# A change to a kernel

A Trainium2 kernel in raw Bass. Each change is traced through the code before it is run; then its result is given, and at the end why.

## The inputs

From the reference program:

~~~python
D_MODEL = 1024
BATCH = 1
SEQ = 128
DEPTH = 2
DEC_BATCH = 1
DEC_SEQ = 512
PAST_LEN = 256
GRID_W = 64
HEAD_DIM = 64
W_A = D_MODEL // 4
W_B = D_MODEL // 2
W_C = D_MODEL - W_A - W_B
H_A = W_A // HEAD_DIM
HD_A = HEAD_DIM
RWKV_DECAY_LORA = 64
RWKV_ICLR_LORA = 64
RWKV_GATE_LORA = 128
DECAY_SCALE = 0.606531
H_B = W_B // HEAD_DIM
DV = HEAD_DIM
DK = HEAD_DIM // 2
ROPE_PAIRS = DK // 4
ROPE_BASE = 10000.0
Q_BLOCK = 128
LRU_BW = HEAD_DIM
LRU_BLOCKS = W_C // LRU_BW
CONV_W = 4
CONV_LEFT = 2
LRU_C = 8.0
PEER_HEADS = 8
PEER_N_KEYS = 128
PEER_TOPK = 16
PEER_DQ = 256
N_EXPERTS = PEER_N_KEYS ** 2
PEER_BLOCK = 128
D_IN = 3 * W_A + 3 * W_B + 2 * W_C
SPLIT_POINTS = (W_A, 2 * W_A, 3 * W_A, 3 * W_A + W_B, 3 * W_A + 2 * W_B, 3 * W_A + 3 * W_B, 3 * W_A + 3 * W_B + W_C)
RMS_EPS = 1e-6
GN_EPS = 64e-5
kernel_name = 'hybrid_diffusion_rwkv7_diffattn_rglru_peer_step'
~~~

The reference program's inputs, by name, type and shape:

~~~text
x_prompt: float32 [1, 128, 1024]
x_sample: float32 [1, 512, 1024]
c: float32 [1, 1024]
cache_k: float32 [1, 2, 8, 256, 64]
cache_v: float32 [1, 2, 8, 256, 64]
state_rwkv: float32 [1, 2, 2, 4, 64, 64]
state_lru: float32 [1, 2, 2, 256]
c_ctx: float32 [1024]
mod_w: float32 [2, 1024, 6144]
mod_b: float32 [2, 6144]
norm1_g: float32 [2, 1024]
norm2_g: float32 [2, 1024]
w_in: float32 [2, 1024, 2816]
w_out: float32 [2, 1024, 1024]
rwkv_w0: float32 [2, 2, 256]
rwkv_wA: float32 [2, 2, 1024, 64]
rwkv_wB: float32 [2, 2, 64, 256]
rwkv_a0: float32 [2, 2, 256]
rwkv_aA: float32 [2, 2, 1024, 64]
rwkv_aB: float32 [2, 2, 64, 256]
rwkv_gA: float32 [2, 1024, 128]
rwkv_gB: float32 [2, 128, 256]
rwkv_kk: float32 [2, 256]
rwkv_ka: float32 [2, 256]
rwkv_rk: float32 [2, 4, 64]
rwkv_ln_g: float32 [2, 256]
diff_lq1: float32 [2, 32]
diff_lk1: float32 [2, 32]
diff_lq2: float32 [2, 32]
diff_lk2: float32 [2, 32]
diff_subln_g: float32 [2, 64]
lru_conv_w: float32 [2, 4, 256]
lru_conv_b: float32 [2, 256]
lru_wa: float32 [2, 2, 4, 64, 64]
lru_ba: float32 [2, 2, 256]
lru_wx: float32 [2, 2, 4, 64, 64]
lru_bx: float32 [2, 2, 256]
lru_lambda: float32 [2, 2, 256]
peer_wq: float32 [2, 1024, 2048]
peer_keys: float32 [2, 8, 2, 128, 128]
peer_u: float32 [2, 16384, 1024]
peer_v: float32 [2, 16384, 1024]
final_norm_g: float32 [1024]
~~~

## The kernel

This version passes the check below. Parts that the changes do not touch are left out, as marked.

~~~python
import itertools
from contextlib import ExitStack
import numpy as np
import concourse.bass as bass
from concourse import mybir
F32 = mybir.dt.float32
U32 = mybir.dt.uint32
F32R = mybir.dt.float32r
BF16 = mybir.dt.bfloat16
ALU = mybir.AluOpType
ACT = mybir.ActivationFunctionType
AX = mybir.AxisListType
P = 128
D = 1024
DEPTH = 2
NS = 512
NPR = 128
NT = NS + NPR
TILES = NT // P
PAST = 256
GRID_W = 64
KC = D // P
HD = 64
# ... lines 24 to 30 left out
CH = 64
PH = 8
TOPK = 16
NKEY = 128
# ... lines 35 to 60 left out
        self.eng, self.sem, self.n = eng, sem, 0
# ... lines 62 to 73 left out
        self.nc, self.ctx, self.dram = nc, ctx, dram
        self.sems = []
        self.n = 0
    def sem(self, name):
        s = self.phase.enter_context(self.nc.semaphore(name))
        self.sems.append(s)
        return s
# ... lines 81 to 87 left out
            def _(pool):
                for x in self.gathers:
                    pool.dma_reset(range(x.num, x.num + 1))
                for a in runs:
                    b = a
                    while b in nums:
                        b += 1
                    pool.sem_clear(range(a, b))
        self.phase.close()
    def sb(self, st, name, shape, dt=F32):
        self.n += 1
        return st.enter_context(self.nc.sbuf_tensor(f"{name}_{self.n}", shape, dt))
class LayerVectors:
    def __init__(self, g, l):
        self.g, self.l = g, l
        self.loaded, self.done, self.ex, self.sp, self.lam_exp = (
            g.sem(x) for x in ("vectors_loaded", "lambda_steps", "lambda_exps", "softplus_steps", "lru_lambda_exp"))
# ... lines 105 to 108 left out
    def load(self, sync):
        sync.dma_start(self.g.vec[:, :], self.g.dram["vecs"][self.l]).then_inc(self.loaded, 16)
    def shifts(self, ve):
        g = self.g
        self.c = Counter(ve, self.done)
        ve.wait_ge(self.loaded, 16)
# ... lines 115 to 121 left out
    def exps(self, act):
        g, nc = self.g, self.g.nc
        act.wait_ge(self.loaded, 16)
# ... lines 125 to 129 left out
    def scalars(self, ve):
        g, c, v = self.g, self.c, self.v
        ve.wait_ge(self.ex, 1)
        c.then(ve.tensor_tensor(g.lam[:, 0:1], g.tiny[:, 2:3], g.tiny[:, 3:4], ALU.subtract))
        c.then(ve.tensor_tensor(g.lam[:, 0:1], g.lam[:, 0:1], v("laminit"), ALU.add))
        c.then(ve.tensor_scalar(g.lam[:, 1:2], g.lam[:, 0:1], -1.0, None, ALU.mult))
        c.then(ve.tensor_scalar(g.lam[:, 2:3], v("laminit"), -1.0, 1.0, ALU.mult, ALU.add))
        c.then(ve.tensor_tensor(g.lam[:, 3:4], g.lam[:, 2:3], v("sub"), ALU.mult))
        c.then(ve.tensor_scalar(g.omka[:, :], v("ka"), -1.0, 1.0, ALU.mult, ALU.add))
        ve.wait_ge(self.sp, 1)
        c.then(ve.tensor_scalar(g.nsp[:, :], g.nsp[:, :], -LRU_C, None, ALU.mult))
def split3(pe, out, lhs, rhs, start=True, stop=True):
    pe.matmul(out, lhs[1], rhs[0], start=start, stop=False)
    pe.matmul(out, lhs[0], rhs[1], start=False, stop=False)
# ... lines 144 to 232 stand in the diff
NLATE = NM - NEARLY
MG = 32
MC = P // MG
class Modulation:
    def __init__(self, g, st, weights, out, n, ring, name="mod"):
        self.g, self.weights, self.out, self.n = g, weights, out, n
        self.R = ring
        self.ring = g.sb(st, "mod_ring", [P, ring, MC, MP])
        self.rows = g.sb(st, "mod_rows", [P, 2, MP])
        self.w_in = [g.sem(f"{name}_w_loaded{i}") for i in range(ring)]
        self.used, self.row, self.turned, self.taken = (
            g.sem(f"{name}_{x}") for x in ("halves_used", "row_taken", "transposed", "columns_taken"))
    def load(self, sync, pieces):
        for i in pieces:
            for n in (2 * i, 2 * i + 1):
# ... lines 248 to 250 left out
                sync.dma_start(self.ring[:, n % self.R, :, :], self.weights(i)[:, kc:kc + MC, :]).then_inc(self.w_in[n % self.R], 16)
    def sums(self, pe, i):
        if i >= 2:
            pe.wait_ge(self.row, i - 1)
        for half in range(2):
            n = 2 * i + half
            pe.wait_ge(self.w_in[n % self.R], 16 * (n // self.R + 1))
# ... lines 258 to 261 left out
    def turn(self, pe, i):
        pe.wait_ge(self.row, i + 1)
        if i >= 1:
            pe.wait_ge(self.taken, i)
        for c in range(MP // P):
            mm = pe.matmul(self.g.ps[:, 7, 2 * c:2 * c + 2], self.rows[:, i % 2, c * P:(c + 1) * P], self.g.groups[:, :],
                           start=True, stop=True)
        mm.then_inc(self.turned, 1)
    def take_row(self, act, i):
# ... lines 271 to 273 left out
        self.g.nc.scalar.activation(self.rows[:, i % 2, :], self.g.ps[:, 5 + i % 2, :], ACT.Copy).then_inc(self.row, 1)
# ... lines 275 to 288 left out
def first_mod_stage(g):
    nc, d = g.nc, g.dram
    loaded, silu, padded, grouped = (g.sem(f"cond_{x}") for x in ("loaded", "silu", "padded", "groups_ready"))
# ... lines 292 to 294 left out
        def _(sync):
            sync.dma_start(g.keep[:, :], d["consts"][:, 0:NKEEP]).then_inc(loaded, 16)
            sync.dma_start(g.cond[:, :, :], d["cond"]).then_inc(loaded, 16)
            mod.load(sync, range(DEPTH * NEARLY))
            sync.dma_start(g.xT[:, :, :], d["x"]).then_inc(loaded, 16)
            sync.wait_ge(loaded, 48)
        @block.vector
        def _(ve):
            ve.memset(g.scond[:, :, :], 0.0).then_inc(padded, 1)
            ve.wait_ge(loaded, 32)
            ve.tensor_reduce(g.groups[:, :], g.ident.rearrange("p (j m) -> p m j", m=MG)[:, 0:2, :], AX.X, ALU.add).then_inc(grouped, 1)
        @block.scalar
        def _(act):
            act.wait_ge(loaded, 32)
            act.wait_ge(padded, 1)
            nc.scalar.activation(g.scond[:, :, 0:2], g.cond[:, :, :], ACT.Silu).then_inc(silu, 1)
            for i in range(DEPTH * NEARLY + 1):
                mod.on_scalar(act, i)
        @block.tensor
        def _(pe):
            pe.wait_ge(silu, 1)
            pe.wait_ge(grouped, 1)
            for i in range(DEPTH * NEARLY + 1):
                mod.on_tensor(pe, i)
def mod_shifts(g, c, products, first, n, norm):
    v, ve = g.v, c.eng
    c.then(ve.tensor_tensor(g.modT[:, first:first + n, :], products,
                            v("mod_b", first, first + n).unsqueeze(2).broadcast_to([P, n, 2]), ALU.add))
    i, name, part = norm
    c.then(ve.tensor_scalar(g.gain[:, i, :, :], g.modT[:, part * KC:(part + 1) * KC, :], 1.0, None, ALU.add))
    c.then(ve.tensor_tensor(g.gain[:, i, :, :], g.gain[:, i, :, :], v(name).unsqueeze(2).broadcast_to([P, KC, 2]), ALU.mult))
def norm_programs(g, st, name, out, gain, shift, squares, low=None, kept=None, roots=None, chunks=None):
# ... lines 327 to 331 left out
    raw = (lambda kc: out[:, kc, :]) if low is None else (lambda kc: t[:, kc % 3, :]) if kept is None else (lambda kc: kept[:, kc, :])
    def scalar_first(act):
        for kc in range(KC):
            nc.scalar.activation(squares[:, kc, :], g.xT[:, kc, :], ACT.Square).then_inc(sq_ready, 1)
    def scalar(act):
# ... lines 337 to 340 left out
        for kc in range(KC):
# ... lines 342 to 346 left out
            if low is not None:
                act.wait_ge(normed, 2 * kc + 1)
                nc.scalar.activation(out[:, kc, :], raw(kc), ACT.Copy).then_inc(normed, 1)
    def tensor(pe):
        for kc in range(KC):
# ... lines 352 to 355 left out
    def vector(ve):
        c = Counter(ve, steps)
        ve.wait_ge(sum_ready, KC)
        c.did(ve.tensor_scalar(rs[:, 0, :], g.flat[:, 0:NT], 1.0 / D, RMS_EPS, ALU.mult, ALU.add))
        ve.wait_ge(r_ready, 1)
        def lower(kc):
            ve.wait_ge(normed, 2 * kc + 2)
            ve.tensor_tensor(low[:, kc, :], raw(kc), out[:, kc, :].bitcast(F32), ALU.subtract).then_inc(lowed, 1)
        for kc in range(KC):
            if low is not None and kept is None and kc >= 3:
                ve.wait_ge(lowed, kc - 2)
            ve.tensor_tensor(raw(kc), g.xT[:, kc, :], rs[:, 0, :], ALU.mult).then_inc(scaled, 1)
            if low is not None and kc >= 1:
                lower(kc - 1)
        if low is not None:
# ... lines 371 to 389 stand in the diff
VP = 2 * P
ROPE = 8
class Recurrence:
    GATE_COLUMN = (5, 7, 10, 12)
    SEQS = ((0, NS), (NS, NT))
    def __init__(self, g, st, l):
# ... lines 396 to 401 left out
        self.last = g.sb(st, "last", [P, 2, CC])
# ... lines 403 to 409 left out
    def load(self, sync):
        sync.wait_ge(self.zero, 1)
        for q in range(2):
            for half in range(2):
                sync.dma_start(self.w[half * HD:(half + 1) * HD, q, :, :, half * HD:(half + 1) * HD],
                               self.g.dram["lru_w"][self.l, q, half]).then_inc(self.wl, 16)
    def store(self, sync):
        sync.wait_ge(self.finished, 2 * CC)
        sync.dma_start(self.g.dram["new_lru"][self.l], self.last[:, :, :]).then_inc(self.out_st, 16)
# ... lines 419 to 433 left out
        for u, first in enumerate(self.GATE_COLUMN):
# ... lines 435 to 444 left out
    def on_scalar(self, act, column, taken, vectors):
        nc, v = self.g.nc, self.g.v
        sums = self.g.flat[:, 1024 * PROJ_RING:1024 * PROJ_RING + NT]
# ... lines 448 to 452 left out
        for u, first in enumerate(self.GATE_COLUMN):
# ... lines 454 to 459 left out
        for u, first in enumerate(self.GATE_COLUMN):
# ... lines 461 to 475 left out
    def a_steps_of(self, u, root):
        before = [x for x in range(4) if self.GATE_COLUMN[x] + 1 <= self.GATE_COLUMN[u] + (2 if root else 1)]
# ... lines 478 to 481 left out
        if column in (2, 3):
            ve.wait_ge(taken, column - 1)
            self.convolve(ve, k, column - 2)
        for u, first in enumerate(self.GATE_COLUMN):
# ... lines 486 to 507 left out
        for u, first in enumerate(self.GATE_COLUMN):
# ... lines 509 to 516 left out
def proj_stage(g, l):
    nc, d, R, W = g.nc, g.dram, PROJ_RING, W_RING
    NV = VTOK // VP
    w_in = [g.sem(f"proj_w_loaded{i}") for i in range(W)]
    w_hi, w_lo, ready, taken, steps = (g.sem(f"proj_{x}") for x in ("w_high", "w_low", "sums_ready", "sums_taken", "lru_steps"))
    vt_ready, vt_taken = g.sem("vtok_ready"), g.sem("vtok_taken")
    loaded, rot, cosd, sind, added = (g.sem(f"rope_{x}") for x in ("consts_loaded", "rotated", "cos_done", "sin_done", "added"))
    with ExitStack() as st, nc.Block() as block:
        tmp = g.sb(st, "ropetmp", [P, 2, 2, NS])
        norm = norm_programs(g, st, "norm1", g.h2[0], lambda kc, c: g.gain[:, 0, kc, c:c + 1],
                             lambda kc, c: g.modT[:, kc, c:c + 1], g.proj, low=g.h2[1],
                             chunks=tmp[:, :, :, :].rearrange("p a b n -> p (a b n)")[:, 0:3 * NT].rearrange("p (s n) -> p s n", n=NT))
        raw = g.sb(st, "proj_raw", [P, W, KC, P])
        hi = g.sb(st, "proj_hi", [P, W, KC, P], F32R)
        lo = g.sb(st, "proj_lo", [P, W, KC, P], F32R)
# ... lines 532 to 538 left out
        def weights(n):
            if n < NPROJ:
                return d["w_proj"][l, n]
            i = (n - NPROJ) // 2
            at = i * VP + value_slots(i)[0].index(n % W) * P
            return d["w_v"][l, :, :, at:at + P]
# ... lines 545 to 551 left out
        def _(pool):
            lru.zero_weights(pool)
            pool.wait_ge(loaded, 32)
            pool.wait_ge(taken, NPROJ)
            for c in range(ROPE):
                if c >= 2:
                    pool.wait_ge(added, c - 1)
                pool.tensor_tensor(tmp[:, 0, c % 2, :], g.proj[:, Q0 + c, 0:NS], cs[:, 0, :], ALU.mult).then_inc(cosd, 1)
        @block.sync
        def _(sync):
            vectors.load(sync)
            for n in range(NW):
                if n >= W:
                    sync.wait_ge(w_lo, n - W + 1)
                sync.dma_start(raw[:, n % W, :, :], weights(n)).then_inc(w_in[n % W], 16)
                if n == W - 1:
                    lru.load(sync)
                    at = CI["cos"][0]
                    sync.dma_start(cs[:, :, :], d["consts"][:, at:at + 2 * NS]).then_inc(loaded, 16)
                    sync.dma_start(perm[:, :], d["consts"][:, CI["perm"][0]:CI["perm"][0] + P]).then_inc(loaded, 16)
            lru.store(sync)
        @block.scalar
        def _(act):
            def high(n):
                act.wait_ge(w_in[n % W], 16 * (n // W + 1))
                slot_free(act, n)
                nc.scalar.activation(hi[:, n % W, :, :], raw[:, n % W, :, :], ACT.Copy).then_inc(w_hi, 1)
            norm["scalar_first"](act)
            for n in range(R):
                high(n)
            norm["scalar"](act)
            high(R)
            vectors.exps(act)
            for n in range(NPROJ):
                lru.on_scalar(act, n, taken, vectors)
                high(n + W)
            for n in range(NPROJ + W, NW):
                high(n)
        @block.tensor
        def _(pe):
            norm["tensor"](pe)
            def chunk(n, h, kc):
                w = (hi[:, n % W, kc, :], lo[:, n % W, kc, :])
                return split3(pe, g.ps[:, 2 * (n % R) + h, 0:H2], w, [x[:, kc, h * H2:(h + 1) * H2] for x in g.h2],
                              start=(kc == 0), stop=(kc == KC - 1))
# ... lines 597 to 620 left out
            for i in range(NV):
                pe.wait_ge(w_lo, NPROJ + 2 * i + 2)
                at = value_slots(i)[1]
                for t in range(TILES):
                    n = i * TILES + t
                    bank = n % (2 * R)
# ... lines 627 to 638 left out
        def _(ve):
            k = Counter(ve, steps)
            def low(n):
                ve.wait_ge(w_hi, n + 1)
                ve.tensor_tensor(lo[:, n % W, :, :], raw[:, n % W, :, :], hi[:, n % W, :, :].bitcast(F32), ALU.subtract).then_inc(w_lo, 1)
# ... lines 644 to 677 left out
def head_sums(g, pe, src, ready, done, n_chunks=CA, first_bank=0):
    for c in range(n_chunks):
        pe.wait_ge(ready, c + 1)
        for bank, (a, b) in enumerate(((0, NS), (NS, NT))):
# ... lines 682 to 684 left out
def rwkv_prepare(g, l, keep, mod):
    nc, d, v = g.nc, g.dram, g.v
    ar, gt, pc = keep
    loaded, first, zs, z_tk = (g.sem(f"rwkv_{x}") for x in ("lora_loaded", "lora_in", "lora_summed", "lora_taken"))
# ... lines 689 to 691 left out
    with ExitStack() as st, nc.Block() as block:
# ... lines 693 to 702 left out
        def _(sync):
            sync.dma_start(wb[:, :, :], d["rwkv_B"][l]).then_inc(loaded, 16)
            sync.dma_start(gb[:, :], d["rwkv_gB"][l]).then_inc(loaded, 16)
            sync.dma_start(sc[:, :, :], d["consts"][:, CI["scanF"][0]:CI["scanF"][0] + 2 * NT]).then_inc(loaded, 16)
            mod.load(sync, range(2))
            sync.dma_start(g.kctx[:, :, :], d["cache_k"][l]).then_inc(caches, 16)
            sync.dma_start(g.vctx[:, :, :], d["cache_v"][l]).then_inc(caches, 16)
            mod.load(sync, range(2, MODS_FIRST))
            sync.dma_start(d["new_v"][l], g.vtok[:, TILES - 1, 256:VTOK]).then_inc(out_done, 16)
            sync.dma_start(d["new_k"][l], g.proj[:, B0:B0 + CB, NS:NT]).then_inc(out_done, 16)
            sync.wait_ge(caches, 32)
            sync.wait_ge(out_done, 32)
        @block.tensor
        def _(pe):
            pe.wait_ge(loaded, 48)
            n = 0
            def sums(lhs, rhs):
# ... lines 720 to 857 left out
def attention_parts(slot):
    u, part = divmod(slot, 3)
    parts = ([("scores", u, 0), ("values", u - 3, 0)],
             [("turn", u - 2, 0)],
             [("turn", u - 2, 1)])[part]
    return [(what, i, half) for what, i, half in parts
            if 0 <= i < len(UNITS) and (what != "values" or i % 2 == 1) and (what != "turn" or half < key_halves(i))]
assert PARTS_A_SLOT * len(SLOTS) >= 3 * (len(UNITS) + 3)
def mix_stage(g, l, keep):
    nc, d = g.nc, g.dram
# ... lines 868 to 873 stand in the diff
        g.sem(x) for x in ("scores_ready", "row_max_ready", "exps_ready", "weights_ready", "second_scaled"))
    comb, t_ready = g.sem("probs_combined"), g.sem("probs_transposed")
    pt_ready, o_ready, o_taken = g.sem("probsT_ready"), g.sem("attn_out_ready"), g.sem("attn_out_taken")
    A, B, C, W, S = 0, 1, 2, 3, 4
    OUT = CA * P
    with ExitStack() as st, nc.Block() as block:
        mask = g.sb(st, "mask", [P, 2, 2 * CH])
        low = g.sb(st, "low", [P, 3, CH])
# ... lines 882 to 887 left out
        sz = g.sb(st, "sz", [P, 2, CA, P])
# ... lines 889 to 913 left out
        def half_keys(u, k):
            return slice(k * KH, (k + 1) * KH) if key_halves(u) == 2 else slice(0, P)
        @block.sync
        def _(sync):
            sync.dma_start(mask[:, :, :], d["consts"][:, CI["maskF"][0]:CI["maskF"][0] + 4 * CH]).then_inc(loaded, 16)
            sync.dma_start(low[:, :, :], d["consts"][:, CI["lowF"][0]:CI["lowF"][0] + 3 * CH]).then_inc(loaded, 16)
# ... lines 920 to 926 stand in the diff
                sync.dma_start(d["new_rwkv"][l, h], sz[rows, :, :, h * HD:(h + 1) * HD]).then_inc(stored, 16)
            sync.wait_ge(stored, 32)
        @block.tensor
        def _(pe):
            def bh(dr, c, t):
                return g.proj[:, BH0 + 2 * dr + c, t * P:(t + 1) * P]
            def kh(dr, c, t):
                return g.proj[:, KH0 + 2 * dr + c, t * P:(t + 1) * P]
            def key_pairs(dr, h, t, bank, at):
                rows = slice(h * HD, (h + 1) * HD)
# ... lines 937 to 949 left out
            def hop(name, step, added):
                ts = [tile(step, dr) for dr in range(2)]
                if name == "pairs":
# ... lines 953 to 959 left out
                    key_pairs(0, 0, ts[0], C, 0).then_inc(ready, 1)
# ... lines 961 to 1065 left out
            def turn(u, k):
                pe.wait_ge(comb, u + 1)
                if half_count(u, k) >= 2:
                    pe.wait_ge(pt_ready, half_count(u, k) - 1)
                if u >= 2:
                    pe.wait_ge(o_taken, u // 2)
                keys = half_keys(u, k)
                for j in range((keys.stop - keys.start) // P):
                    at = keys.start + j * P
                    mm = pe.transpose(g.ps[:, W, j * P:(j + 1) * P], pd[:, u % 2, at:at + P], g.ident)
                mm.then_inc(t_ready, 1)
            def values(u):
                _, t = UNITS[u]
                pe.wait_ge(pt_ready, half_count(u, key_halves(u) - 1))
                n = 1 if t == TILES - 1 else (NS + PAST) // P
                for k in range(n):
                    for v in (u - 1, u):
                        h = UNITS[v][0]
                        col = slice(256 + h * HD, 256 + (h + 1) * HD)
                        if t == TILES - 1:
                            vk = g.vtok[:, t, col]
                        elif k < NS // P:
                            vk = g.vtok[:, k, col]
                        else:
                            vk = g.vctx[:, k - NS // P, h * HD:(h + 1) * HD]
                        base = (h % 2) * HD
# ... lines 1092 to 1104 stand in the diff
                elif name == "state0":
                    fill(A)
                nx += name in XSUMS
                na += name.startswith("square")
                for part in range(PARTS_A_SLOT * slot, PARTS_A_SLOT * (slot + 1)):
                    for what, u, k in attention_parts(part):
                        if what == "scores":
# ... lines 1112 to 1114 left out
                        else:
                            turn(u, k)
        @block.scalar
        def _(act):
# ... lines 1119 to 1124 left out
            def scale_second(u):
                act.wait_ge(r_ready, u + 1)
                nc.scalar.activation(flat_probs(u, 1), flat_probs(u, 1), ACT.Copy, scale=sm[:, u % 2, 3:4]).then_inc(scaled, 1)
            def take_turned(u, k):
# ... lines 1129 to 1132 left out
                nc.scalar.activation(pt[:, u % 2, keys], g.ps[:, W, 0:keys.stop - keys.start], ACT.Copy).then_inc(pt_ready, 1)
            def take_keys(n):
                act.wait_ge(bt_ready, n)
                nc.scalar.activation(bt[:, (n - 1) % 2, :, :].rearrange("p i n -> p (i n)"), g.ps[:, (B, C)[n % 2], :], ACT.Copy).then_inc(bt_taken, 1)
            def take(slot, step, name):
                if name.startswith("square"):
                    act.wait_ge(ready, slot + 1)
                    n = int(name[6:])
                    if n == 1:
                        nc.scalar.activation(pw, by_unit(A), ACT.Copy).then_inc(bya, 1)
                        take_keys(2 * step + 2)
                    else:
                        nc.scalar.activation(pwt[:, (n + 1) % 2, :, :], by_unit(C), ACT.Copy).then_inc(bya, 1)
                elif name == "lower":
                    take_keys(2 * step + 1)
                elif name == "inverse":
                    act.wait_ge(tok_ready, step + 1)
                    nc.scalar.activation(tv[:, :, :], g.ps[:, B, :].rearrange("p (i n) -> p i n", i=2), ACT.Copy).then_inc(tok_taken, 1)
            for slot, (step, name) in enumerate(SLOTS):
                take(slot, step, name)
                for virtual in range(PARTS_A_SLOT * slot, PARTS_A_SLOT * (slot + 1)):
                    u, part = divmod(virtual, 3)
# ... lines 1155 to 1162 left out
        def _(ve):
# ... lines 1164 to 1168 left out
            def take(step, name, sums):
# ... lines 1170 to 1189 left out
                elif name in XWITH:
                    ve.wait_ge(xready, sums)
                    ve.tensor_copy(pw.rearrange("p (d h) n -> p d h n", d=2), pair_sums[:, :, :, 0, :]).then_inc(byv, 1)
                    last = ve.tensor_tensor(x.rearrange("p (d h) n -> p d h n", d=2), x.rearrange("p (d h) n -> p d h n", d=2),
# ... lines 1194 to 1198 left out
                elif name == "inverse":
                    last = ve.tensor_tensor(x, x, by_unit(C), ALU.add)
                else:
                    i = int(name[-1])
                    if name.startswith("rhs"):
                        ve.wait_ge(tok_taken, step + 1)
                        last = ve.tensor_tensor(rh[:, :], tv[:, i, :], g.ps[:, A, 0:CA * P], ALU.add)
                    elif name.startswith("sa"):
                        last = ve.tensor_copy(sa[:, :], g.ps[:, B, 0:CA * P])
                    else:
                        o.then(ve.tensor_tensor(szt[:, :, :, :].rearrange("p d c n -> p d (c n)"), sz[:, :, :, :].rearrange("p d c n -> p d (c n)"),
                                                g.ps[:, B:C + 1, 0:CA * P], ALU.add))
                        for dr in range(2):
                            ch = 2 * ts[dr] + half(i, dr)
                            for c in range(CA):
                                last = ve.scalar_tensor_tensor(sz[:, dr, c, :], szt[:, dr, c, :], pc[:, dr, c, ch:ch + 1],
# ... lines 1215 to 1217 left out
                        if i == 1:
                            for dr in range(2):
                                out = g.outT[:, 0:CA, ts[dr] * P:(ts[dr] + 1) * P]
                                o.wait()
                                last = ve.tensor_tensor(out, out, half_bank((A, B)[dr], 1), ALU.add)
# ... lines 1223 to 1228 left out
            def weights(u):
                ve.wait_ge(e_done, 2 * u + 2)
                o.then(ve.reciprocal(sm[:, u % 2, 2:4], sm[:, u % 2, 0:2]))
                ve.tensor_scalar(sm[:, u % 2, 3:4], sm[:, u % 2, 3:4], g.lam[:, 1:2], None, ALU.mult).then_inc(r_ready, 1)
            def combine(u):
# ... lines 1234 to 1236 left out
                n = flat_probs(u, 0)
                ve.scalar_tensor_tensor(pd[:, u % 2, 0:n.shape[-1]], n, sm[:, u % 2, 2:3], flat_probs(u, 1),
                                        ALU.mult, ALU.add).then_inc(comb, 1)
            def out(u):
                h, t = UNITS[u]
                ve.wait_ge(o_ready, u // 2 + 1)
# ... lines 1243 to 1249 stand in the diff
                nx += name in XSUMS
                take(step, name, nx).then_inc(xsum if name in XWITH else byv, 1)
                if step == TILES - 1 and name == "state1":
                    ve.wait_ge(byv, slot + 1)
                    ve.sem_inc(final, 1)
                for virtual in range(PARTS_A_SLOT * slot, PARTS_A_SLOT * (slot + 1)):
                    u, part = divmod(virtual, 3)
                    if part == 0 and 0 <= u - 1 < len(UNITS):
                        weights(u - 1)
                    if part <= 1 and u < len(UNITS):
                        row_max(u, part)
                    if part == 2 and 0 <= u - 1 < len(UNITS):
# ... lines 1262 to 1265 left out
def mix_finish(g, l, keep):
    nc, v = g.nc, g.v
    ar, gt, pc = keep
    sq, sums, taken, logs, roots, bonus, steps, late = (
        g.sem(f"tail_{x}") for x in ("squared", "summed", "taken", "logs", "roots", "bonus_in", "steps", "mod_late_steps"))
    MEANS, SQUARES, BONUS = 0, CA, CA + CB + CA
    with ExitStack() as st, nc.Block() as block:
# ... lines 1273 to 1277 left out
        def _(sync):
            mod.load(sync, range(NLATE - MODS_FIRST))
        @block.tensor
        def _(pe):
            def sum_heads(n, src):
                if n >= 2:
                    pe.wait_ge(taken, n - 1)
                for bank, (a, b) in enumerate(((0, NS), (NS, NT))):
                    mm = pe.matmul(g.ps[:, 2 * (n % 2) + bank, 0:b - a], g.bones, src[:, a:b], start=True, stop=True)
                mm.then_inc(sums, 1)
# ... lines 1288 to 1298 left out
        def _(act):
            for c in range(CB):
                nc.scalar.activation(s[:, c, :], g.outT[:, CA + c, :], ACT.Square).then_inc(sq, 1)
            for c in range(CA):
                act.wait_ge(taken, MEANS + c + 1)
                nc.scalar.activation(s[:, CB + c, :], g.outT[:, c, :], ACT.Square).then_inc(sq, 1)
            for c in range(CB + CA):
                act.wait_ge(taken, SQUARES + c + 1)
                nc.scalar.activation(s[:, c, :], s[:, c, :], ACT.Ln).then_inc(logs, 1)
            for c in range(CB + CA):
                act.wait_ge(logs, c + 1)
                nc.scalar.activation(s[:, c, :], s[:, c, :], ACT.Exp, scale=-0.5).then_inc(roots, 1)
            for i in range(mod.n + 1):
                mod.on_scalar(act, i)
        @block.vector
        def _(ve):
            k = Counter(ve, steps)
            for c in range(CA):
                ve.wait_ge(sums, MEANS + c + 1)
                ve.scalar_tensor_tensor(g.outT[:, c, :], flat(MEANS + c), -1.0 / HD, g.outT[:, c, :], ALU.mult, ALU.add).then_inc(taken, 1)
# ... lines 1319 to 1321 left out
            for c in range(CB + CA):
                ve.wait_ge(sums, SQUARES + c + 1)
                ve.tensor_scalar(s[:, c, :], flat(SQUARES + c), 1.0 / HD, SUB_EPS if c < CB else GN_EPS, ALU.mult, ALU.add).then_inc(taken, 1)
            for c in range(CA):
                ve.wait_ge(sums, BONUS + c + 1)
                ve.tensor_tensor(bo[:, c, :], flat(BONUS + c), g.proj[:, V0 + c, :], ALU.mult).then_inc(taken, 1)
            for c in range(CB):
                ve.wait_ge(roots, c + 1)
                k.did(ve.scalar_tensor_tensor(g.outT[:, CA + c, :], g.outT[:, CA + c, :], g.lam[:, 3:4], s[:, c, :],
                                              ALU.mult, ALU.mult))
            ve.wait_ge(taken, BONUS + CA)
            for c in range(CA):
                ve.wait_ge(roots, CB + c + 1)
                k.did(ve.scalar_tensor_tensor(g.outT[:, c, :], g.outT[:, c, :], v("lng", c, c + 1), s[:, CB + c, :], ALU.mult, ALU.mult))
            k.wait()
            for c in range(CA):
                k.did(ve.tensor_tensor(g.outT[:, c, :], g.outT[:, c, :], bo[:, c, :], ALU.add))
            k.wait()
            for c in range(CA):
                k.did(ve.tensor_tensor(g.outT[:, c, :], g.outT[:, c, :], gt[:, c, :], ALU.mult))
# ... lines 1342 to 1353 stand in the diff
IN_SELECT = 52
U_RING = 4
SPARSE = 2
ND = NT - SPARSE * P
ORDER = [*range(TILES - SPARSE, TILES), *range(TILES - SPARSE)]
class HiddenAhead:
# ... lines 1360 to 1366 left out
    def load(self, sync, n, slot, first=False):
        if not first:
            sync.wait_ge(self.h_ready, n - U_RING + 1)
        sync.dma_start(self.u[:, slot, :, :], self.g.dram["peer_u"][self.l, n]).then_inc(self.u_in[slot], 16)
    def products(self, pe, slot, bank, chunks):
        for kc in chunks:
            mm = pe.matmul(self.g.ps[:, bank, 0:ND], self.u[:, slot, kc, :], self.x[:, kc, 0:ND], start=(kc == 0), stop=(kc == KC - 1))
        return mm
    def hidden(self, pe, n, times, first=False):
# ... lines 1376 to 1382 left out
    def gelu_to_spill(self, act, n, slot, times, first=False):
# ... lines 1384 to 1386 left out
    def spill(self, sync, n, slot):
        sync.wait_ge(self.h_taken, n + 1)
        sync.dma_start(self.g.dram["hidden"][:, bass.ds(n, 1), :], self.hh[:, slot, :].unsqueeze(1)).then_inc(self.spilled[slot], 16)
class Gathered:
    def __init__(self, g, st):
        self.rows = [g.sb(st, "rows", [P, P], U32) for _ in range(SPARSE)]
# ... lines 1393 to 1400 left out
        rows = bass.IndirectOffsetOnAxis(self.rows[x][:, slot:slot + 1], 0)
# ... lines 1402 to 1404 left out
Q_RING = 4
# ... lines 1406 to 1432 left out
def select_stage(g, l, h, v16, i16, sel, hid, own):
    nc, d = g.nc, g.dram
    NC = 2 * PH
    w_in = [g.sem(f"query_w_loaded{i}") for i in range(Q_RING)]
    ready, taken = g.sem("query_sums_ready"), g.sem("query_columns_taken")
# ... lines 1438 to 1452 left out
    with ExitStack() as st, nc.Block() as block:
        norm = norm_programs(g, st, "norm2", h, lambda kc, c: g.gain[:, 1, kc, c:c + 1],
                             lambda kc, c: g.modT[:, 3 * KC + kc, c:c + 1], h, roots=sel[:, 0:2, :])
        raw = g.sb(st, "query_raw", [P, Q_RING, KC, P])
# ... lines 1457 to 1459 left out
        s2 = g.sb(st, "s2", [P, 2, TILES - SPARSE, NKEY])
# ... lines 1461 to 1467 left out
        hi = g.sb(st, "hi", [P, 2, PH, TOPK], U32)
# ... lines 1469 to 1492 left out
        def _(pool):
            pool.wait_ge(listed, 1)
            for m in range(DOTS_AHEAD):
                if m >= SELECT_RING:
                    pool.wait_ge(used, m - SELECT_RING + 1)
                own.gather(pool, d["peer_u_rows"], 0, m, ring[:, m % SELECT_RING, :]).then_inc(row_in[m % SELECT_RING], 16)
        @block.tensor
        def _(pe):
            def chunk(i, kc):
                return pe.matmul(g.ps[:, SUMS + i % 2, 0:width(i)], raw[:, i % Q_RING, kc, :], h[:, kc, tokens_of(i)],
                                 start=(kc == 0), stop=(kc == KC - 1))
            def column(i):
                pe.wait_ge(w_in[i % Q_RING], 16 * (i // Q_RING + 1))
                pe.wait_ge(taken, i - 1)
                for kc in range(KC):
                    mm = chunk(i, kc)
                mm.then_inc(ready, 1)
# ... lines 1510 to 1554 left out
        def _(act):
            def take(i):
                act.wait_ge(ready, i + 1)
                if i >= 2:
                    act.wait_ge(sc_ready, i - 1)
                nc.scalar.activation(q[:, i % 2, 0:width(i)], g.ps[:, SUMS + i % 2, 0:width(i)], ACT.Copy).then_inc(taken, 1)
# ... lines 1561 to 1730 left out
GT_N = 32
TG = ND // GT_N
GB = 4
NG = NKEY // GB
H2 = NT // 2
# ... lines 1736 to 1770 left out
def gates_stage(g, l, sel, hid, store, head):
    nc, d = g.nc, g.dram
    b_ready, a_ready, mm_ready, taken = (g.sem(f"gate_{x}") for x in ("b_onehots", "a_onehots", "products", "taken"))
    a_eq, a_act, steps = g.sem("gate_a_equal"), g.sem("gate_a_by_scalar"), g.sem("gate_steps")
    N0 = IN_SELECT
    with ExitStack() as st, nc.Block() as block:
        iota = g.sb(st, "iota_tokens", [P, NKEY, DUO], BF16)
        s16 = g.sb(st, "sel16", [P, 2 + PARTS, ND], BF16)
        rest = g.sb(st, "rest", [P, 2, ND])
# ... lines 1780 to 1870 left out
        def _(sync):
            def tile(t, q, i, last):
                if not (last and q >= 2):
                    hid.load(sync, t + (N0 + U_RING), q)
                hid.spill(sync, t + N0, q % 2)
                sync.wait_ge(taken, t * NO + (NO + 1))
                sync.dma_start(d["gates"][:, :, bass.ds(t, 1), :],
                               stage[:, q % 2, :, :].rearrange("p (g b) n -> p g (b n)", b=GB).unsqueeze(2)).then_inc(store[q % 2], 16)
            for j in range(2):
                head.load_v(sync, 0, j)
            turns(sync, tile)
        @block.gpsimd
        def _(pool):
            for m in range(RING):
                head.gather(pool, m)
def experts_stage(g, l, hid, gates_stored, own, sel, head):
# ... lines 1887 to 1892 left out
    v_hi, v_lo, weighed, w_hi, w_lo, added = (
# ... lines 1894 to 1897 left out
    with ExitStack() as st, nc.Block() as block:
        gw = sel[:, :, :].rearrange("p a n -> p (a n)")[:, 0:TG * GB * GT_N].rearrange("p (t b n) -> p t b n", t=TG, b=GB)
        x2 = [g.sb(st, f"x{x}", [P, KC, ND], F32R) for x in ("hi", "lo")]
        u2 = [g.sb(st, f"u{x}", [P, 2, KC, P], F32R) for x in ("hi", "lo")]
        v2 = [g.sb(st, f"v{x}", [P, GB, D], F32R) for x in ("hi", "lo")]
        w2 = [g.sb(st, f"w{x}", [P, GB, ND], F32R) for x in ("hi", "lo")]
# ... lines 1904 to 1912 left out
        def _(pool):
            for m in range(RING, ROWS):
                pool.wait_ge(used, m - RING + 1)
                head.gather(pool, m)
        @block.sync
        def _(sync):
# ... lines 1919 to 1926 left out
            def turn(i, spilled, more):
# ... lines 1928 to 1954 left out
        def _(pe):
# ... lines 1956 to 1970 left out
            def turn(i, first=False, last=False):
                for b in range(2):
                    hidden(i, b)
                for j in range(GB):
                    output(i, j, first and j == 0, last and j == GB - 1)
# ... lines 1976 to 1981 left out
        def _(act):
# ... lines 1983 to 1994 left out
            def w_high(i, j):
# ... lines 1996 to 1998 left out
            def turn(i, last):
                for j in (2, 3):
                    v_high(i, j)
                    hid.gelu(act, i * 2 + (AHEAD + j - 2), j - 2).then_inc(hid.h_taken, 1)
                    w_high(i, j)
                if not last:
                    for b in range(2):
                        u_high(i + 1, b)
                    for j in range(2):
                        v_high(i + 1, j)
                    for j in range(2):
                        w_high(i + 1, j)
# ... lines 2011 to 2034 left out
        def _(ve):
# ... lines 2036 to 2053 left out
            def w_low(i, j):
# ... lines 2055 to 2076 left out
            def turn(i, last):
# ... lines 2078 to 2133 left out
def fold_stage(g, acc):
# ... lines 2135 to 2137 left out
    with ExitStack() as st, nc.Block() as block:
        y = g.sb(st, "y", [P, TILES - SPARSE, D])
        @block.scalar
        def _(act):
            for t in range(TILES - SPARSE):
                nc.scalar.activation(y[:, t, :], g.flat[:, 1024 * (t + 1):1024 * (t + 2)], ACT.Copy).then_inc(moved, 1)
        @block.tensor
        def _(pe):
            for n, t in enumerate(tiles):
                if n >= 4:
                    pe.wait_ge(tk, n - 3)
                if n:
                    pe.wait_ge(moved, min(n, TILES - SPARSE))
                for kc in range(KC):
                    at = 1024 * (n % 4) + kc * P
                    src = (y[:, t, :] if t < TILES - SPARSE else acc[:, t - (TILES - SPARSE), :])[:, kc * P:(kc + 1) * P]
                    mm = pe.transpose(g.flat[:, at:at + P], src, g.ident)
                mm.then_inc(tr, 1)
        @block.vector
        def _(ve):
            for n, t in enumerate(tiles):
                ve.wait_ge(tr, n + 1)
                c = int(t == TILES - 1)
                for kc in range(KC):
                    at = 1024 * (n % 4) + kc * P
                    x = g.xT[:, kc, t * P:(t + 1) * P]
                    i = ve.scalar_tensor_tensor(x, g.flat[:, at:at + P], g.modT[:, 5 * KC + kc, c:c + 1], x, ALU.mult, ALU.add)
                i.then_inc(tk, 1)
def build(nc, dram):
    ctx = ExitStack()
    with ctx:
        g = Program(nc, ctx, dram)
        g.ps = ctx.enter_context(nc.psum_tensor("ps", [P, 8, 512], F32))
        g.flat = g.ps[:, :, :].rearrange("p b n -> p (b n)")
        g.xT = g.sb(ctx, "xT", [P, KC, NT])
# ... lines 2173 to 2183 left out
        g.modT = g.sb(ctx, "modT", [P, 6 * KC, 2])
# ... lines 2185 to 2191 left out
        with nc.Fori(0, DEPTH) as l:
            g.begin()
            with ExitStack() as s1:
                g.proj = g.sb(s1, "proj", [P, NPROJ + 1, NT])
                g.vtok = g.sb(s1, "vtok", [P, TILES, VTOK])
                with ExitStack() as s2:
                    g.h2 = [g.sb(s2, f"h{x}", [P, KC, NT], F32R) for x in ("hi", "lo")]
                    proj_stage(g, l)
                g.outT = g.sb(s1, "outT", [P, KC, NT])
                with ExitStack() as s2:
                    g.kctx = g.sb(s2, "kctx", [P, CB, PAST])
                    g.vctx = g.sb(s2, "vctx", [P, PAST // P, 512])
                    keep = (g.sb(s2, "ar", [P, 2, CA, TILES, 2, P]), g.sb(s2, "gt", [P, CA, NT]), g.sb(s2, "pc", [P, 2, CA, NT // CH]))
                    with ExitStack() as s3:
                        mod = Modulation(g, s3, lambda i: dram["mod_late"][l, i], g.modL, MODS_FIRST, 4)
# ... lines 2207 to 2216 stand in the diff
                h = g.sb(s1, "h", [P, KC, NT])
                hid = HiddenAhead(g, s1, l, h)
                own = Gathered(g, s1)
                sel = g.sb(s1, "sel", [P, 3, NT])
                with ExitStack() as s3:
                    v16 = g.sb(s3, "v16", [P, TILES, 2 * PH, TOPK])
# ... lines 2223 to 2231 left out
        with ExitStack() as s1:
# ... lines 2233 to 2236 left out
                def _(act):
                    final["scalar_first"](act)
                    final["scalar"](act)
                block.tensor(final["tensor"])
                block.vector(final["vector"])
            with nc.Block() as block:
                @block.sync
                def _(sync):
                    sync.dma_start(dram["y"], out[:, :, :]).then_inc(y_out, 16)
                    sync.wait_ge(y_out, 16)
# ... lines 2247 to 2270 left out
def kernel(**inputs):
# ... lines 2272 to 2275 left out
    def chunks(x):
# ... lines 2277 to 2326 left out
    dram = {k: nc.dram_tensor(k, a.shape, F32, kind="ExternalInput").ap() for k, a in arrays.items()}
# ... lines 2328 to 2331 left out
    for k, s in outs.items():
        dram[k] = nc.dram_tensor(k, s, F32, kind="ExternalOutput").ap()
    dram["gates"] = nc.dram_tensor("gates", (P, NG, TG, GB * GT_N), F32, kind="Internal").ap()
    dram["hidden"] = nc.dram_tensor("hidden", (P, AHEAD, ND), F32, kind="Internal").ap()
# ... lines 2336 to 2345 left out
~~~

## The check

Each version is built for the chip and then run in the instruction-level simulator with its race detector on. The run must end, and the outputs must be finite and agree with the reference within bounds. A version can fail by a data race, a semaphore race, a deadlock, NaN or inf, wrong values, a read of memory that it has not written, or a refusal by the build. The simulator fills memory that was never written with NaN and refuses most reads of bytes that still belong to an earlier tile.

## Change 1, to the kernel above

~~~diff
--- before.py
+++ after.py
@@ -144,89 +144,32 @@
     return pe.matmul(out, lhs[0], rhs[0], start=False, stop=stop)
 def halves(ap):
     return ap.rearrange("p (h n) -> p h n", n=H2)
-def gemm(g, name, weights, n_out, R, SR, rhs, take, source, prefetch=None):
-    nc = g.nc
-    w_in = [g.sem(f"{name}_w_loaded{i}") for i in range(R)]
-    w_hi, w_lo, ready, taken = (g.sem(f"{name}_{x}") for x in ("w_high", "w_low", "sums_ready", "sums_taken"))
+def out_product(g, weights, src, take):
+    nc, R = g.nc, 4
+    w_in = [g.sem(f"wout_loaded{i}") for i in range(R)]
+    ready, taken = g.sem("wout_sums_ready"), g.sem("wout_sums_taken")
     with ExitStack() as st, nc.Block() as block:
-        before = source(st)
-        raw = g.sb(st, f"{name}_raw", [P, R, KC, P])
-        hi = g.sb(st, f"{name}_hi", [P, SR, KC, P], F32R)
-        lo = g.sb(st, f"{name}_lo", [P, SR, KC, P], F32R)
+        raw = g.sb(st, "wout_raw", [P, KC, KC, P])
         @block.sync
         def _(sync):
-            sync.sem_inc(w_lo, R)
-            if prefetch is not None:
-                prefetch(sync)
-            with sync.Fori(0, n_out // R) as i:
-                for j in range(R):
-                    sync.wait_ge(w_lo, i * R + (j + 1))
-                    sync.dma_start(raw[:, j, :, :], weights(i * R + j)).then_inc(w_in[j], 16)
-        @block.scalar
-        def _(act):
-            act.sem_inc(ready, SR)
-            def high(i, j):
-                i, j = i + j // R, j % R
-                act.wait_ge(w_in[j], i * 16 + 16)
-                act.wait_ge(ready, i * R + (j + 1))
-                nc.scalar.activation(hi[:, j % SR, :, :], raw[:, j, :, :], ACT.Copy).then_inc(w_hi, 1)
-            before["scalar_first"](act)
-            for j in range(SR):
-                high(0, j)
-            before["scalar"](act)
-            with act.Fori(0, n_out // R - 1) as i:
-                for j in range(R):
-                    high(i, j + SR)
-            for j in range(R - SR):
-                high(n_out // R - 1, j + SR)
+            for oc in range(KC):
+                sync.dma_start(raw[:, oc, :, :], weights(oc)).then_inc(w_in[oc % R], 16)
         @block.tensor
         def _(pe):
-            before["tensor"](pe)
-            def chunk(j, h, kc):
-                w = (hi[:, j % SR, kc, :], lo[:, j % SR, kc, :])
-                return split3(pe, g.ps[:, 2 * j + h, 0:H2], w, [x[:, kc, h * H2:(h + 1) * H2] for x in rhs],
-                              start=(kc == 0), stop=(kc == KC - 1))
-            def column(i, j):
-                pe.wait_ge(w_lo, i * R + (j + 1 + R))
-                pe.wait_ge(taken, i * R + (j + 1))
-                for h in range(2):
+            for oc in range(KC):
+                pe.wait_ge(w_in[oc % R], 16 * (oc // R + 1))
+                if oc >= R:
+                    pe.wait_ge(taken, oc - R + 1)
+                for bank, (a, b) in enumerate(((0, NS), (NS, NT))):
                     for kc in range(KC):
-                        mm = chunk(j, h, kc)
+                        mm = pe.matmul(g.ps[:, 2 * (oc % R) + bank, 0:b - a], raw[:, oc, kc, :], src[:, kc, a:b],
+                                       start=(kc == 0), stop=(kc == KC - 1))
                 mm.then_inc(ready, 1)
-            pe.wait_ge(w_lo, SR + R)
-            for kc in range(KC):
-                pe.wait_ge(before["chunk_low"], kc + 1)
-                for j in range(SR):
-                    for h in range(2):
-                        mm = chunk(j, h, kc)
-                    if kc == KC - 1:
-                        mm.then_inc(ready, 1)
-            for j in range(SR, R):
-                column(0, j)
-            with pe.Fori(0, n_out // R - 1) as i:
-                for j in range(R):
-                    column(i + 1, j)
         @block.vector
         def _(ve):
-            ve.sem_inc(taken, R)
-            def low(i, j):
-                i, j = i + j // R, j % R
-                ve.wait_ge(w_hi, i * R + (j + 1))
-                s = j % SR
-                ve.tensor_tensor(lo[:, s, :, :], raw[:, j, :, :], hi[:, s, :, :].bitcast(F32), ALU.subtract).then_inc(w_lo, 1)
-            def turn(i, last):
-                for j in range(R):
-                    ve.wait_ge(ready, i * R + (j + 1 + SR))
-                    take(ve, i * R + j, g.ps[:, 2 * j:2 * j + 2, 0:H2]).then_inc(taken, 1)
-                    if not (last and j + SR >= R):
-                        low(i, j + SR)
-            before["vector_first"](ve)
-            for j in range(SR):
-                low(0, j)
-            before["vector"](ve)
-            with ve.Fori(0, n_out // R - 1) as i:
-                turn(i, False)
-            turn(n_out // R - 1, True)
+            for oc in range(KC):
+                ve.wait_ge(ready, oc + 1)
+                take(ve, oc, 2 * (oc % R)).then_inc(taken, 1)
 MP = 512
 NM = 6 * D // MP
 NEARLY = 2 * D // MP
@@ -371,19 +314,6 @@
             lower(KC - 1)
     return {"scalar_first": scalar_first, "scalar": scalar, "tensor": tensor, "vector_first": lambda ve: None, "vector": vector,
             "chunk_low": lowed, "chunk": normed}
-def split_programs(g, name, src, hi, lo):
-    nc = g.nc
-    high, low = g.sem(f"{name}_high"), g.sem(f"{name}_low")
-    def highs(act, chunks):
-        for kc in chunks:
-            nc.scalar.activation(hi[:, kc, :], src[:, kc, :], ACT.Copy).then_inc(high, 1)
-    def lows(ve, chunks):
-        for kc in chunks:
-            ve.wait_ge(high, kc + 1)
-            ve.tensor_tensor(lo[:, kc, :], src[:, kc, :], hi[:, kc, :].bitcast(F32), ALU.subtract).then_inc(low, 1)
-    first, rest = range(KC // 2), range(KC // 2, KC)
-    return {"scalar_first": lambda act: highs(act, first), "scalar": lambda act: highs(act, rest), "tensor": lambda pe: None,
-            "vector_first": lambda ve: lows(ve, first), "vector": lambda ve: lows(ve, rest), "chunk_low": low}
 PROJ_ORDER = [*range(X0, X0 + 4), LW, LA, LG, *range(R0, Q0 + 2), *range(Q0 + 2, X0)]
 PROJ_RING = 3
 W_RING = 4
@@ -868,6 +798,7 @@
     ar, gt, pc = keep
     ready, byv, bya, xready, xsum = (g.sem(x) for x in ("products_ready", "by_vector", "by_scalar", "inverse_products", "inverse_sums"))
     loaded, zeroed, stored, own, final = (g.sem(f"scan_{x}") for x in ("loaded", "zeroed", "stored", "steps", "final_states"))
+    state_in = g.sem("scan_state_loaded")
     bt_ready, bt_taken, tok_ready, tok_taken = (
         g.sem(x) for x in ("keys_turned", "turned_keys_taken", "token_products", "token_products_taken"))
     s_ready, m_ready, e_done, r_ready, scaled = (
@@ -920,7 +851,7 @@
             sync.wait_ge(zeroed, 1)
             for h in range(2):
                 rows = slice(h * HD, (h + 1) * HD)
-                sync.dma_start(sz[rows, :, :, h * HD:(h + 1) * HD], d["state_rwkv"][l, h]).then_inc(loaded, 16)
+                sync.dma_start(sz[rows, :, :, h * HD:(h + 1) * HD], d["state_rwkv"][l, h]).then_inc(state_in, 16)
             sync.wait_ge(final, 1)
             for h in range(2):
                 rows = slice(h * HD, (h + 1) * HD)
@@ -1092,13 +1023,14 @@
                         mm = pe.matmul(g.ps[base:base + HD, W, KH:KH + P], vk, pt[:, v % 2, k * P:(k + 1) * P],
                                        start=(k == 0), stop=(k == n - 1), skip_group_check=True)
                 mm.then_inc(o_ready, 1)
-            pe.wait_ge(loaded, 64)
             na = nx = 0
             for slot, (step, name) in enumerate(SLOTS):
                 if slot:
                     pe.wait_ge(byv, slot)
                 if na:
                     pe.wait_ge(bya, na)
+                if (step, name) == (0, "rhs0"):
+                    pe.wait_ge(state_in, 32)
                 hop(name, step, nx)
                 if name in ("rhs0", "rhs1", "sa0", "sa1"):
                     fill(C)
@@ -1243,7 +1175,7 @@
                 ve.tensor_copy(g.outT[:, CA + h // 2, t * P:(t + 1) * P], g.ps[:, W, KH:KH + P]).then_inc(o_taken, 1)
             ve.memset(sz[:, :, :, :], 0.0).then_inc(zeroed, 1)
             o.then(ve.memset(g.outT[:, 0:CA, :], 0.0))
-            ve.wait_ge(loaded, 64)
+            ve.wait_ge(loaded, 32)
             nx = 0
             for slot, (step, name) in enumerate(SLOTS):
                 ve.wait_ge(ready, slot + 1)
@@ -1342,12 +1274,10 @@
             ve.wait_ge(mod.taken, mod.n)
             mod_shifts(g, Counter(ve, late), g.modL[:, :, :], 2 * KC, 4 * KC, (1, "n2", 4))
 def residual_take(g, part):
-    def take(ve, oc, sums):
-        for a, b in ((0, H2), (H2, NS), (NS, NT)):
-            c, h = int(a >= NS), a // H2
-            x = g.xT[:, bass.ds(oc, 1), a:b]
-            i = ve.scalar_tensor_tensor(x, sums[:, h:h + 1, a - h * H2:b - h * H2], g.modT[:, bass.ds(part * KC + oc, 1), c], x,
-                                        ALU.mult, ALU.add)
+    def take(ve, oc, bank):
+        for c, (a, b) in enumerate(((0, NS), (NS, NT))):
+            x = g.xT[:, oc, a:b]
+            i = ve.scalar_tensor_tensor(x, g.ps[:, bank + c, 0:b - a], g.modT[:, part * KC + oc, c:c + 1], x, ALU.mult, ALU.add)
         return i
     return take
 AHEAD = 64
@@ -2207,10 +2137,7 @@
                         rwkv_prepare(g, l, keep, mod)
                     mix_stage(g, l, keep)
                     mix_finish(g, l, keep)
-                with ExitStack() as s2:
-                    out2 = [g.sb(s2, f"out{x}", [P, KC, NT], F32R) for x in ("hi", "lo")]
-                    gemm(g, "wout", lambda oc: dram["w_out"][l, oc], KC, 4, 2, out2, residual_take(g, 2),
-                         lambda st: split_programs(g, "out", g.outT, *out2))
+                out_product(g, lambda oc: dram["w_out"][l, oc], g.outT, residual_take(g, 2))
             g.end()
             g.begin()
             with ExitStack() as s1:
~~~

### Trace

1. The hunks, in order.
   - `gemm` is replaced by `out_product`. Its names are `raw` [128, 8, 8, 128] F32, four `w_in` semaphores, `ready`, `taken` and PSUM banks 0 to 7. The Fori loops, the `hi`/`lo` splits and the `w_lo`/`w_hi` semaphores go.
   - `split_programs` is removed.
   - In `mix_stage`, `state_in` is a new semaphore, and the two state DMAs now increment it instead of `loaded`.
   - In `mix_stage`'s tensor program, `pe.wait_ge(loaded, 64)` goes and `pe.wait_ge(state_in, 32)` appears before the hop `(0, "rhs0")`.
   - In its vector program the `loaded` wait falls from 64 to 32.
   - `residual_take` gets a bank number and two token ranges instead of three.
   - In `build`, `out2` goes and `out_product` reads `g.outT`.

2. Space. `raw` is 8·8·128·4 = 32 KiB a partition. Removed are raw 16 KiB, `hi` 8, `lo` 8 and `out2` 2·8·640·4 = 40 KiB. The need at this point shrinks, so there is room.

3. Operands. `pe.matmul(g.ps[:, 2 * (oc % R) + bank, 0:b - a], raw[:, oc, kc, :], src[:, kc, a:b], ...)` takes F32 on both sides. `g.outT` and `raw` come from `sb` with its default F32, so the types match. Stationary is [128,128]; moving is 512 columns, then 128. Outputs are 512 fp32 = 2 KiB, exactly one bank, and 512 B in the next. With oc % 4 = 3 the banks are 6 and 7. Each accumulation group has its own bank, kc 0 starting and kc 7 stopping it, so no group clears another's bits. Legal.

4. The take. `scalar_tensor_tensor(x, g.ps[:, bank + c, 0:b - a], g.modT[:, part * KC + oc, c:c + 1], x, ...)` has one PSUM tensor, one SBUF tensor and a [P,1] scalar. Range 0:512 uses c = 0 and 512:640 uses c = 1, in banks `bank` and `bank + 1`, matching the tensor program. The old three ranges used the same conditions for the same tokens. Indices are static Python ints, as the loop is unrolled. Values are right in plain fp32.

5. PSUM reuse. For oc = 0..3 there is no wait; these banks were last used in earlier blocks. For oc = 4 the tensor engine waits `taken` ≥ 1, which comes from the second instruction of the take of oc 0; VectorE is strict FIFO, so the first has been served before it. For oc = 7 it waits for 4, the take of oc 3, which emptied banks 6 and 7. `ready` sits on the last matmul of the 640 tokens, and matmuls complete in program order, so `ve.wait_ge(ready, oc + 1)` covers both banks. Closed by those waits.

6. Who writes `g.outT` before the read? `rwkv_prepare`, `mix_stage` and `mix_finish`, in earlier Blocks. The removed `split_programs` also read it at its start with no semaphore, so the dependency is across Blocks as it was.

7. `mix_stage`: can `loaded` ≥ 32 be met by the wrong DMAs? The printed increments on `loaded` are now only `mask` and `low`, 2·16 = 32, so the wait needs both in full. `state_in` gets two DMAs and is awaited at 32, the total. Neither is ambiguous.

8. `mix_stage`: who reads `sz`, `mask` or `low` early? The state DMA follows `sync.wait_ge(zeroed, 1)`, after the memset of `sz`. The tensor engine reads the state from hop rhs0 on, after its wait for `state_in`; that this is the first such hop lies in lines left out. VectorE first touches `sz` in its state step, after `ve.wait_ge(ready, slot + 1)` for a slot past rhs0, so it is ordered through the tensor engine. VectorE reads the masks after its own `loaded` wait, and from slot 1 on the tensor engine waits `byv`, which VectorE increments after that wait. Slot 0 uses `g.proj` in the printed `key_pairs`.

9. Weight loads in `out_product`. The sync queue runs `for oc in range(KC): sync.dma_start(raw[:, oc, :, :], weights(oc)).then_inc(w_in[oc % R], 16)` with no wait at all. Destinations differ (eight slots), so no write overlaps a reader. But semaphores are four for eight loads: w_in[0] gets 16 from oc 0 and 16 from oc 4, w_in[3] from oc 3 and oc 7. Can both be in flight together? Nothing on the queue stands between them.

10. The waits: `pe.wait_ge(w_in[oc % R], 16 * (oc // R + 1))`. For oc = 0 the target is 16 on w_in[0]. With DMA 0 and DMA 4 both outstanding, the 16 can be, say, 12 engine completions of DMA 0 and 4 of DMA 4. The Trainium skill, in "DMA: Bandwidth & Descriptors", says exactly this: two DMAs in flight sharing one semaphore let a wait for the first's count pass before its data has landed, and completion is not FIFO per issuing engine. For oc = 4 the target is 32, the full total, which is sound; oc = 0..3 are not.

11. Did a removed wait cover this? The old code had `sync.wait_ge(w_lo, i * R + (j + 1))` before each load: the second load of slot j was issued only after the split of the first, hence after its semaphore reached 16. With eight slots the data hazard vanished and this wait went, but it also separated the increments. In `proj_stage` the kept `sync.wait_ge(w_lo, n - W + 1)` still does so. No line in the new sync program does.

12. Could an ordering close it from elsewhere? The loads depend on no consumer, so no chain orders the increments of oc 4 after the wait for oc 0. The read of `raw[:, 0]` is hence unordered with its DMA too, but that follows from the ambiguous wait.

13. Weighing: the mix hunks, PSUM reuse and operands close. The one fault is w_in[0..3], each shared by two unordered DMAs with a partial wait at 16. It is present on every schedule as a wait that different increments can meet; a stale read or a data race is only a possible sequel. The forecast is a semaphore race at the weight waits of `out_product`.

Verdict before the run: it fails with a semaphore race (chance of passing: 8 in 100).

### Result

The version failed with a semaphore race.

~~~text
SemaphoreRace: PE (I-7381) waits for semaphore $215 wout_loaded0 >= 16, which can be met by SP (I-7342) (incremented it to 16) and also by SP (I-7362) (incremented it to 32): on hardware the wait may pass after either.
~~~

## Trying a fix

Steps 9 to 11 found this fault: `wout_loaded0`, $215, is `w_in[0]`; PE's wait for 16 belongs to oc 0, and SP's I-7342 and I-7362 are the loads of oc 0 and oc 4. Each load gets its own semaphore, which also cures `w_in[1]` to `w_in[3]` and keeps all eight loads free of waits.

~~~diff
--- before.py
+++ after.py
@@ -147,5 +147,5 @@
 def out_product(g, weights, src, take):
     nc, R = g.nc, 4
-    w_in = [g.sem(f"wout_loaded{i}") for i in range(R)]
+    w_in = [g.sem(f"wout_loaded{i}") for i in range(KC)]
     ready, taken = g.sem("wout_sums_ready"), g.sem("wout_sums_taken")
     with ExitStack() as st, nc.Block() as block:
@@ -154,9 +154,9 @@
         def _(sync):
             for oc in range(KC):
-                sync.dma_start(raw[:, oc, :, :], weights(oc)).then_inc(w_in[oc % R], 16)
+                sync.dma_start(raw[:, oc, :, :], weights(oc)).then_inc(w_in[oc], 16)
         @block.tensor
         def _(pe):
             for oc in range(KC):
-                pe.wait_ge(w_in[oc % R], 16 * (oc // R + 1))
+                pe.wait_ge(w_in[oc], 16)
                 if oc >= R:
                     pe.wait_ge(taken, oc - R + 1)
~~~

Each of the eight semaphores receives 16 from one DMA, and PE waits for that whole total, so no other increment can meet the wait. Four more semaphores are needed; with `wout_loaded0` at $215, consecutive numbers would end at $224 for `taken`, likely within the 256. The PSUM ring still uses R = 4. The remaining risk is a fault in `mix_stage` that rests on lines left out, though the run reported none there. Chance of passing: 88 in 100.

The patched version passed the check.

The run confirms that eight semaphores, one for each load, remove the semaphore race and that four more of them fit; the patched version was not run on a chip. The patch cures the fault: 16 is now the full total of each wait. It adds no order and gives up no overlap or part of the change, only four more semaphores. The consecutive numbering up to $224 stays a guess, since the result prints no numbers.

## Why change 1 failed

The rule that decides the case is the one step 10 takes from the Trainium skill's page "DMA: Bandwidth & Descriptors". Before the change, `sync.wait_ge(w_lo, i * R + (j + 1))` held the second load of a slot until the first had been split, hence landed. A chip could be harmed too: the page reports stale data seen on trn2 from this sharing in one test program.

The trace in hindsight. The trace's forecast was right. Steps 9 to 11 decided it, and they hold. Step 8 is false in passing. It says "VectorE first touches `sz` in its state step", but VectorE's `ve.memset(sz[:, :, :, :], 0.0).then_inc(zeroed, 1)` comes earlier; the state DMA waits for it, so the order holds. Step 8 also rested on left-out hop lines for slot 0 and for rhs0 being the first reader of the state. The patched version keeps the `state_in` and `loaded` waits, the `residual_take` change and the PSUM reuse unchanged, and it passed, so those doubts are settled for the simulator.

To carry over. When a change gives each load its own buffer and drops the wait that paced slot reuse, check whether that wait also kept two DMAs on one semaphore apart. A wait for at least a count is ambiguous when an increment that it did not count is ordered neither after the wait nor after the increments that it counted, and can meet the wait in place of one of them.
